# A change to a kernel

A Trainium2 kernel in raw Bass. Each change is traced through the code before it is run; then its result is given, and at the end why.

## The inputs

From the reference program:

~~~python
D_MODEL = 1024
BATCH = 1
SEQ = 512
DEPTH = 2
N_MIXERS = 2
EPS = 1e-6
BLOCK = 128
SWA_HEADS = 16
SWA_KV_HEADS = 2
SWA_HEAD_DIM = 64
WINDOW = 128
SWA_GROUP = SWA_HEADS // SWA_KV_HEADS
SWA_QKV_DIM = (SWA_HEADS + 2 * SWA_KV_HEADS) * SWA_HEAD_DIM
DIFF_HEADS = 8
DIFF_HEAD_DIM = 64
DIFF_QKV_DIM = 3 * DIFF_HEADS * 2 * DIFF_HEAD_DIM
D_FF = 2816
CONV_WIDTH = 3
N_A_LAYERS = (DEPTH + 1) // 2
N_B_LAYERS = DEPTH // 2
kernel_name = "hybrid_swa_sink_diffattn_alibi_convffn"
_drawn_inputs = setup_inputs
def setup_inputs(seed: int = 0) -> dict:
    key = jax.random.key(seed)
    ks = jax.random.split(key, 24)
    f32 = jnp.float32
    def nrm(k, shape, scale):
        return jax.random.normal(k, shape, f32) * scale
    def gain(k, shape):
        return 1.0 + 0.02 * jax.random.normal(k, shape, f32)
    return {
        "x": jax.random.normal(ks[0], (BATCH, SEQ, D_MODEL), f32),
        "mix_pre_g": gain(ks[1], (DEPTH, D_MODEL)),
        "mix_post_g": gain(ks[2], (DEPTH, D_MODEL)),
        "ffn_pre_g": gain(ks[3], (DEPTH, D_MODEL)),
        "ffn_post_g": gain(ks[4], (DEPTH, D_MODEL)),
        "swa_w_qkv": nrm(ks[5], (N_A_LAYERS, D_MODEL, SWA_QKV_DIM), D_MODEL ** -0.5),
        "swa_sinks": nrm(ks[6], (N_A_LAYERS, SWA_HEADS), 1.0),
        "swa_w_o": nrm(ks[7], (N_A_LAYERS, SWA_HEADS * SWA_HEAD_DIM, D_MODEL),
                        (SWA_HEADS * SWA_HEAD_DIM) ** -0.5),
        "diff_w_qkv": nrm(ks[8], (N_B_LAYERS, D_MODEL, DIFF_QKV_DIM), D_MODEL ** -0.5),
        "diff_lam_q1": nrm(ks[9], (N_B_LAYERS, DIFF_HEAD_DIM), 0.1),
        "diff_lam_k1": nrm(ks[10], (N_B_LAYERS, DIFF_HEAD_DIM), 0.1),
        "diff_lam_q2": nrm(ks[11], (N_B_LAYERS, DIFF_HEAD_DIM), 0.1),
        "diff_lam_k2": nrm(ks[12], (N_B_LAYERS, DIFF_HEAD_DIM), 0.1),
        "diff_subln_g": gain(ks[13], (N_B_LAYERS, 2 * DIFF_HEAD_DIM)),
        "diff_w_o": nrm(ks[14], (N_B_LAYERS, DIFF_HEADS * 2 * DIFF_HEAD_DIM, D_MODEL),
                         (DIFF_HEADS * 2 * DIFF_HEAD_DIM) ** -0.5),
        "ffn_w_up": nrm(ks[15], (DEPTH, D_MODEL, 2 * D_FF), D_MODEL ** -0.5),
        "ffn_conv_w": nrm(ks[16], (DEPTH, CONV_WIDTH, 2 * D_FF), CONV_WIDTH ** -0.5),
        "ffn_conv_b": nrm(ks[17], (DEPTH, 2 * D_FF), 0.01),
        "ffn_w_down": nrm(ks[18], (DEPTH, D_FF, D_MODEL), D_FF ** -0.5),
    }
def setup_inputs(seed=0):
    import zlib
    import numpy as np
    out = dict(_drawn_inputs(seed))
    spreads = {}
    factors = {'ffn_post_g': 3.284,
     'diff_lam_q1': 20.456,
     'diff_lam_k1': 49.253,
     'diff_subln_g': 40.024,
     'ffn_conv_b': 4.377,
     'diff_lam_q2': 8.0,
     'diff_lam_k2': 8.0}
    for name, (base, spread) in spreads.items():
        noise = np.random.default_rng([zlib.crc32(name.encode()), seed]).standard_normal(out[name].shape)
        drawn = base * np.exp(spread * noise) if base else spread * noise
        out[name] = __import__('jax').numpy.asarray(drawn.astype(out[name].dtype))
    for name, factor in factors.items():
        out[name] = (out[name] * factor).astype(out[name].dtype)
    return out
~~~

## The kernel

This version passes the check below. Parts that the changes do not touch are left out, as marked.

~~~python
import math
from contextlib import ExitStack
import concourse.bass as bass
from concourse import mybir
ALU = mybir.AluOpType
ACT = mybir.ActivationFunctionType
F32 = mybir.dt.float32
F32R = mybir.dt.float32r
P = 128
EPS = 1e-6
BANK = 512
HI, LO = 0, 1
RING = 4
MASKED = -1e37
FLT_MAX = 3.4028234663852886e38
def build(nc, x, mix_pre_g, mix_post_g, ffn_pre_g, ffn_post_g, swa_w_qkv, swa_sinks, swa_w_o,
          diff_w_qkv, diff_lam_q1, diff_lam_k1, diff_lam_q2, diff_lam_k2, diff_subln_g, diff_w_o,
          ffn_w_up, ffn_conv_w, ffn_conv_b, ffn_w_down, out):
    _, S, D = x.shape
    KD = D // P
    TT = S // P
    DH = 64
    SWA_H = swa_sinks.shape[1]
    SWA_G = 2
    DIFF_H = D // (2 * DH)
    FF = ffn_w_down.shape[1]
    KF = FF // P
    TAPS = ffn_conv_w.shape[1]
    STEPS = SWA_H // SWA_G
    assert (S, D, STEPS, DIFF_H, KD, TT) == (512, 1024, 8, 8, 8, 4) and KF % 2 == 0 and TAPS == 3
    UCOLS = KD * P
    LAMBDA_INIT = 0.8 - 0.6 * math.exp(-0.3 * 1)
# ... lines 33 to 36 left out
        first = len(units)
        units.extend([None] * n)
        return first
    U_QKV = [0, 0]
    U_WO, U_UP, U_DOWN = [0, 0], [0, 0], [0, 0]
    U_QKV[0] = stage_units(2 + STEPS)
    U_WO[0] = stage_units(KD)
    U_UP[0] = stage_units(2 * KF)
    U_DOWN[0] = stage_units(KF)
    U_V1 = stage_units(8)
    U_QKV[1] = stage_units(2 * DIFF_H)
    U_WO[1] = stage_units(KD)
    U_UP[1] = stage_units(2 * KF)
# ... lines 50 to 67 left out
    with ExitStack() as ctx:
        top = [(nc.sbuf_base + 31) // 32 * 32]
        def place(name, cols, dt, at=None):
            off = top[0] if at is None else at
            t = nc.alloc_sbuf_tensor_at(name, [P, cols], dt, offset=off)
            if at is None:
                top[0] += cols * 4
            return t, off + cols * 4
# ... lines 76 to 82 left out
        oT_t, e = place("oT", 2 * KD * S, F32R, at=region)
        wo_aside_t, attn = place("wo_aside", 4 * 2 * UCOLS, F32R, at=e)
        gpost_t, e = place("gain_post", D, F32, at=region_end)
        gpre_t, e = place("gain_pre", D, F32, at=e)
        yg_t, e = place("branch", D, F32, at=e)
        xs_t, e = place("x_scaled", D, F32, at=e)
        junk_t, e = place("squares", D, F32, at=e)
        assert e <= nc.sbuf_usable_end, (e, nc.sbuf_usable_end)
        conv_t, e = place("conv", 2 * 2 * S, F32, at=region_end)
        prod_t, e = place("gated", 2 * S, F32, at=e)
        rows_t, e = place("conv_rows", 2 * (TAPS + 1) * P, F32, at=attn)
        lamv_t, e = place("lambda_vectors", 4 * DH, F32, at=e)
        k0_t, e = place("kT0", S, F32, at=attn)
        v0_t, e = place("v0", S, F32, at=e)
        vT0_t, e = place("vT0", S, F32, at=e)
        q0_t, e = place("qT0", S, F32, at=e)
        p0_t, e = place("probs0", 8 * 2 * WIN, F32, at=e)
        at0_t, e = place("probsT0", 14 * P, F32, at=e)
        on0_t, e = place("o0", S, F32, at=e)
        assert e <= region_end + 4 * D
        bias0_t, e = place("alibi0", 4 * 2 * WIN, F32, at=region_end + 8 * D)
# ... lines 104 to 110 left out
        on1_t, e = place("o1", S, F32, at=e)
        oc1_t, e = place("o1_clamped", S, F32, at=e)
        bias1_t, e = place("alibi1", S, F32, at=e)
        assert e <= nc.sbuf_usable_end, (e, nc.sbuf_usable_end)
        hT = hT_t[:, :].rearrange("p (s k t) -> p s k t", s=2, k=KD)
# ... lines 116 to 119 left out
        actT = actT_t[:, :].rearrange("p (s k t) -> p s k t", s=2, k=KF)
        oT = oT_t[:, :].rearrange("p (s k t) -> p s k t", s=2, k=KD)
        conv = conv_t[:, :].rearrange("p (b s t) -> p b s t", b=2, s=2)
        prod = prod_t[:, :].rearrange("p (b t) -> p b t", b=2)
        conv_rows = rows_t[0:2 * KF, :].rearrange("c (l w p) -> c l w p", l=2, p=P)
        lamv = lamv_t[:, :].rearrange("p (a d) -> p a d", a=4)
# ... lines 126 to 138 left out
        ident = small(P)
        conv_c = small(2 * (TAPS + 1) * 2 * KF).rearrange("p (l w c) -> p l w c", l=2, w=TAPS + 1)
        sinks = small(SWA_H)
        neg_sinks = small(SWA_H)
        subln = small(1)
        sub_gain = small(1)
        minus_half = small(TT)
        lam_sums = small(2)
# ... lines 147 to 159 left out
        recips = small(8)
# ... lines 161 to 166 left out
        r_o = small(4)
        ps_t = ctx.enter_context(nc.psum_tensor("ps", [P, 8 * BANK], F32))
        ps = ps_t[:, :].rearrange("p (b n) -> p b n", b=8)
        U_BANK, S_BANK, T_BANK, O_BANK = 0, 2, 5, 7
        NS, NT = 3, 2
# ... lines 172 to 174 left out
        small_landed = sem("small_landed")
# ... lines 176 to 180 left out
        w_lo = sem("w_lo")
        unit_used = sem("unit_used")
# ... lines 183 to 185 left out
        lam_step = sem("lam_step")
# ... lines 187 to 196 left out
        x_scaled = sem("x_scaled")
        x_turned = sem("x_turned")
        h_hi = sem("h_hi")
        h_lo = sem("h_lo")
        qk_out = sem("qk_out")
# ... lines 202 to 208 left out
        recip = sem("recip")
# ... lines 210 to 214 left out
        pv_done = sem("pv_done")
        o_clamped = sem("o_clamped")
        o_sq = sem("o_sq")
        o_norm_step = sem("o_norm_step")
        o_ready = sem("o_ready")
        o_turned = sem("o_turned")
        oT_hi = sem("oT_hi")
        oT_lo = sem("oT_lo")
# ... lines 223 to 225 left out
        conv_done = sem("conv_done")
# ... lines 227 to 230 left out
        NORMS = 5
        QK0 = [0, 2 + STEPS]
# ... lines 233 to 251 left out
        def score_cols(l, blocks, which):
            at = 0
# ... lines 254 to 261 left out
        def tiles_before(s):
            return TT * s
# ... lines 264 to 270 left out
        def wait_product(eng, s, m):
            if m < TT - 1:
                eng.wait_ge(y_ready, (TT - 1) * (s - 1) + m + 1)
# ... lines 274 to 279 stand in the diff
        @block.sync
        def _(sp):
            def free_raw(u):
                if u >= RING:
                    sp.wait_ge(w_lo, u - RING + 1)
            def load(u, dst, src):
                sp.dma_start(dst, src).then_inc(raw_landed[u % RING], 16)
            def whole(u, shape_k=KD):
                return raw[:, u % RING, :].rearrange("p (k n) -> p k n", k=shape_k)
            def load_gains(s):
                if s > 0:
                    sp.dma_start(gpost_t[:, :], post_gain(s).broadcast_to([P, D])).then_inc(gain_post_landed, 16)
                if s < NORMS - 1:
                    sp.dma_start(gpre_t[:, :], pre_gain(s).broadcast_to([P, D])).then_inc(gain_pre_landed, 16)
            def load_qkv0(c):
                u = U_QKV[0] + c
                free_raw(u)
                if c < 2:
                    col = SWA_H * DH + c * P
                    load(u, whole(u), qkv0_v[:, :, col:col + P])
                else:
                    for g in range(SWA_G):
                        col = (g * STEPS + c - 2) * DH
                        load(u, whole(u)[:, :, g * DH:(g + 1) * DH], qkv0_v[:, :, col:col + DH])
            for m in range(TT):
# ... lines 305 to 311 stand in the diff
                free_raw(u)
                for g in range(SWA_G):
                    load(u, raw[g * DH:(g + 1) * DH, u % RING, :], wo0_v[g, k])
            for l in range(2):
                if l == 1:
                    for c in range(8):
                        u = U_V1 + c
# ... lines 319 to 431 left out
        def w_parts(u):
            if held_aside(u):
                return wo_aside[:, (u - U_WO[0 if u < U_V1 else 1]) % 4, :, :]
            return w_ring[:, ring_index[u] % RING, :, :]
# ... lines 436 to 439 left out
        def _(act):
# ... lines 441 to 449 left out
            def split_hi(u):
                act.wait_ge(raw_landed[u % RING], landed(u))
                free_w(act, u)
                nc.scalar.activation(w_parts(u)[:, HI, :], raw[:, u % RING, :], ACT.Copy).then_inc(w_hi, 1)
            def branch_square(s, m):
                wait_product(act, s, m)
                if m:
                    act.wait_ge(x_sq if s < NORMS - 1 else y_sq,
                                tiles_before(s) + m if s < NORMS - 1 else 2 * (y_before(s) + m))
                for half in range(2):
                    if half:
                        act.wait_ge(y_gained, 2 * (y_before(s) + m) + 1)
                        act.wait_ge(y_sq, 2 * (y_before(s) + m) + 1)
                    nc.scalar.activation(junk_t[:, half * BANK:(half + 1) * BANK], ps[:, 2 * m + half, :], ACT.Square,
                                         scale=D ** -0.5,
                                         accum_out=ss_y[:, 2 * m + half:2 * m + half + 1]).then_inc(y_sq, 1)
            def x_square(s, m):
                if s == 0:
                    act.wait_ge(x_landed[m], 16)
                    if m:
                        act.wait_ge(x_sq, m)
                else:
                    act.wait_ge(y_sq, 2 * (y_before(s) + m) + 2)
                    act.wait_ge(x_new, y_before(s) + m + 1)
                nc.scalar.activation(junk_t[:, :], xr[:, m, :], ACT.Square, scale=D ** -0.5,
                                     accum_out=ss_x[:, m:m + 1]).then_inc(x_sq, 1)
            def hT_hi(s, m):
# ... lines 477 to 496 stand in the diff
            def exp_blocks(l, i):
                order = [b for bank in BLOCKS[l] for b in bank]
                for e, (m, n) in enumerate(order):
                    act.wait_ge(scored, 8 * (STEPS * l + i) + e + 1)
                    if e == 0 and l + i > 0:
                        act.wait_ge(recip, STEPS * l + i)
# ... lines 503 to 506 left out
            def oT_hi_part(l, i):
                act.wait_ge(o_turned, STEPS * l + i + 1)
                if l == 0:
                    ins = nc.scalar.activation(oT[:, HI, i, :], ps[:, O_BANK, :], ACT.Copy)
                else:
                    ins = nc.scalar.activation(oT[:, HI, i, :], ps[:, O_BANK, :], ACT.Identity, bias=0.0, scale=sub_gain)
                ins.then_inc(oT_hi, 1)
            def probsT_out(l, i):
                dst = probsT0 if l == 0 else probsT1
                for g in range(NGRP[l]):
                    n = T0[l] + NGRP[l] * i + g
                    act.wait_ge(t_ready, n + 1)
# ... lines 519 to 525 stand in the diff
            split_hi(5)
            copy_out(0, 2, U_QKV[0] + 2, q0_t[:, :])
            split_hi(6)
            act.wait_ge(lam_step, 2)
            nc.scalar.activation(lam_exps, lam_sums, ACT.Exp).then_inc(lam_exp, 1)
            for i in range(STEPS):
                exp_blocks(0, i)
                if i:
                    act.wait_ge(denoms, i)
                for g in range(SWA_G):
# ... lines 536 to 552 stand in the diff
                    c, val = j // 2, j % 2
                    act.wait_ge(unit_used, it * 4 + (U_UP[l] + j + 1))
                    if not first:
                        act.wait_ge(gated, it * 2 + (KF * l + c - 1))
                    col = val * KF + c
                    w_last = conv_c[:, l, TAPS - 1, :]
# ... lines 559 to 562 left out
                def gelu(it, c):
                    act.wait_ge(conv_done, it * 4 + (2 * KF * l + 2 * c + 1))
# ... lines 565 to 569 left out
                def split_ahead(it, j):
                    u = U_UP[l] + j
                    act.wait_ge(raw_landed[u % RING], it * 16 + landed(u + RING))
                    act.wait_ge(unit_used, it * 4 + (u + 1))
                    nc.scalar.activation(w_parts(u)[:, HI, :], raw[:, u % RING, :], ACT.Copy).then_inc(w_hi, 1)
# ... lines 575 to 583 left out
                with act.Fori(1, KF // 2) as it:
                    pair(it, False)
# ... lines 586 to 596 stand in the diff
                    act.wait_ge(unit_used, U_V1 + c + 1)
                    for m in range(TT):
                        nc.scalar.activation(v1[:, m, (c // 4) * BANK:(c // 4 + 1) * BANK],
                                             ps[:, c // 4 * 4 + m, :], ACT.Copy).then_inc(v_out, 1)
            uq = U_QKV[1]
            copy_out(1, 0, uq, q1_t[:, :])
# ... lines 603 to 605 left out
            def o_squares(h):
                act.wait_ge(o_clamped, h + 1)
                if h:
                    act.wait_ge(o_norm_step, 5 * h)
                for n in range(TT):
                    a = oc1_t[:, n * P:(n + 1) * P]
# ... lines 612 to 647 stand in the diff
                nc.vector.tensor_tensor(p[:, LO, :], raw[:, u % RING, :], p[:, HI, :].bitcast(F32),
                                        ALU.subtract).then_inc(w_lo, 1)
            def branch_gain(s, m):
                wait_product(dve, s, m)
                if m == 0:
                    dve.wait_ge(gain_post_landed, 16 * s)
                else:
                    dve.wait_ge(x_new, y_before(s) + m)
                for half in (1, 0):
                    if half == 0:
                        dve.wait_ge(y_sq, 2 * (y_before(s) + m) + 1)
                    cols = slice(half * BANK, (half + 1) * BANK)
                    nc.vector.tensor_tensor(yg_t[:, cols], ps[:, 2 * m + half, :], gpost_t[:, cols],
                                            ALU.mult).then_inc(y_gained, 1)
            def update_x(s, m):
                n = y_before(s) + m + 1
                dve.wait_ge(y_gained, 2 * n)
                dve.wait_ge(y_rs, n)
                nc.vector.scalar_tensor_tensor(out=xr[:, m, :], in0=yg_t[:, :], scalar=r_y[:, m:m + 1],
                                               in1=xr[:, m, :], op0=ALU.mult, op1=ALU.add).then_inc(x_new, 1)
            def scale_x(s, m):
                n = tiles_before(s) + m + 1
                if m == 0:
                    dve.wait_ge(gain_pre_landed, 16 * (s + 1))
                if s == 0:
                    dve.wait_ge(x_landed[m], 16)
                else:
                    dve.wait_ge(x_new, y_before(s) + m + 1)
                if n > 1:
                    dve.wait_ge(x_turned, n - 1)
                dve.wait_ge(x_rs, n)
                nc.vector.scalar_tensor_tensor(out=xs_t[:, :], in0=xr[:, m, :], scalar=r_x[:, m:m + 1],
                                               in1=gpre_t[:, :], op0=ALU.mult, op1=ALU.mult).then_inc(x_scaled, 1)
            def hT_lo(s, m):
                dve.wait_ge(h_hi, tiles_before(s) + m + 1)
# ... lines 683 to 704 stand in the diff
                    n_bank = S0[l] + i * len(BLOCKS[l]) + b
                    dve.wait_ge(scores_ready, n_bank + 1)
                    for w, (m, n) in enumerate(blocks):
# ... lines 708 to 726 left out
            def oT_lo_part(l, i):
                dve.wait_ge(oT_hi, STEPS * l + i + 1)
                hi = oT[:, HI, i, :].bitcast(F32)
                if l == 0:
                    ins = nc.vector.tensor_tensor(oT[:, LO, i, :], ps[:, O_BANK, :], hi, ALU.subtract)
                else:
# ... lines 733 to 739 stand in the diff
            for u in (4, 5, 6):
                split_lo(u)
            dve.wait_ge(v_turned, 1)
            nc.vector.tensor_copy(v0_t[:, :], ps[:, O_BANK, :]).then_inc(v_out, 1)
            dve.wait_ge(lam_exp, 1)
            lam_op(nc.vector.tensor_tensor(lam_diff, lam_exps[:, 1:2], lam_exps[:, 0:1], ALU.subtract))
# ... lines 746 to 755 stand in the diff
                dve.wait_ge(sink_exp, 2 * (i + 1))
                if i:
                    dve.wait_ge(recip, i)
                nc.vector.tensor_tensor(denom, sums, sink_exps, ALU.add).then_inc(denoms, 1)
                dve.wait_ge(denoms, i + 1)
                if i:
# ... lines 762 to 780 stand in the diff
                    c, val = j // 2, j % 2
                    col = val * KF + c
                    dve.wait_ge(conv_first, it * 4 + (2 * KF * l + j + 1))
                    for t, s_ in ((1, conv_mid), (0, conv_done)):
                        back = TAPS - 1 - t
# ... lines 786 to 788 left out
                        nc.vector.scalar_tensor_tensor(
                            out=conv[:, c, val, back:S], in0=ps[:, j, 0:S - back],
                            scalar=wt[:, bass.ds(it * 2 + col, 1)],
                            in1=conv[:, c, val, back:S], op0=ALU.mult, op1=ALU.add).then_inc(s_, 1)
# ... lines 793 to 821 left out
                with dve.Fori(1, KF // 2) as it:
                    pair(it, False)
# ... lines 824 to 846 stand in the diff
                nc.vector.reciprocal(recips, sums).then_inc(recip, 1)
                dve.wait_ge(recip, STEPS + h + 1)
                nc.vector.tensor_scalar(lam_recips, recips[:, TT:2 * TT], neg_lam, None, ALU.mult).then_inc(lam_recip, 1)
                dve.wait_ge(lam_recip, h + 1)
                if h + 1 < DIFF_H:
                    split_lo(uq + 6 + 2 * h)
                for n in range(TT):
                    dve.wait_ge(map1_scaled, 4 * h + n + 1)
                    a = probs_of(1, 0, n)
# ... lines 856 to 879 stand in the diff
                for n, (ws, as_) in enumerate(((HI, HI), (HI, LO), (LO, HI))):
# ... lines 881 to 906 stand in the diff
                for b, blocks in enumerate(BLOCKS[l]):
                    n_bank = S0[l] + i * len(BLOCKS[l]) + b
                    if n_bank >= S0[l] + NS:
                        pe.wait_ge(scored, blocks_through(n_bank - NS + 1))
                    for w, (m, n) in enumerate(blocks):
# ... lines 912 to 914 left out
                        mm = nc.tensor.matmul(ps[:, S_BANK + n_bank % NS, lo:hi], q[r, n * P:(n + 1) * P],
                                              k[r, j * P:j * P + hi - lo], start=True, stop=True)
                    mm.then_inc(scores_ready, 1)
            def turn_probs(l, i):
                for g in range(NGRP[l]):
# ... lines 920 to 922 left out
                    for b, (m, n, j) in enumerate(TURNS[l][4 * g:4 * g + 4]):
# ... lines 924 to 928 left out
                        mm = nc.tensor.transpose(ps[:, T_BANK + n_grp % NT, b * P:(b + 1) * P],
                                                 probs_of(l, m, n, a, a + 1), ident)
                    mm.then_inc(t_ready, 1)
            def probs_v(l, i):
# ... lines 933 to 935 left out
                for n in range(TT):
                    for m in range(SWA_G if l == 0 else 1):
                        j0, nj = keys_of(l, n)
                        for j in range(j0, j0 + nj):
                            b = turned[(m, n, j)]
                            pe.wait_ge(t_taken, T0[l] + NGRP[l] * i + b // 4 + 1)
                            if l == 0:
                                dst = ps[:, O_BANK, n * P + m * DH:n * P + (m + 1) * DH]
                                lhs, rhs = probsT0[:, b, :], v0[:, j, m * DH:(m + 1) * DH]
                            else:
                                dst = ps[:, O_BANK, n * P:(n + 1) * P]
                                lhs, rhs = probsT1[:, b, :], v1[:, j, i * P:(i + 1) * P]
                            mm = nc.tensor.matmul(dst, lhs, rhs, start=j == j0, stop=j == j0 + nj - 1)
                mm.then_inc(pv_done, 1)
            def turn_o(l, i):
                pe.wait_ge(o_ready, STEPS * l + i + 1)
                src = on0_t if l == 0 else on1_t
                for n in range(TT):
                    mm = nc.tensor.transpose(ps[:, O_BANK, n * P:(n + 1) * P], src[:, n * P:(n + 1) * P], ident)
                mm.then_inc(o_turned, 1)
            def token_rows(m, k, u, acts, ks, release):
                p = w_parts(u)
                for half in range(2):
                    mm = three_passes(ps[:, 2 * m + half, :], lambda s: p[:, s, half * BANK:(half + 1) * BANK],
                                      lambda s: acts[:, s, k, m * P:(m + 1) * P], k == 0, k == ks - 1, False)
                if release:
# ... lines 962 to 1021 stand in the diff
            for j in range(TT):
                mm = nc.tensor.transpose(ps[:, O_BANK, j * P:(j + 1) * P], vT0_t[:, j * P:(j + 1) * P], ident)
# ... lines 1024 to 1078 stand in the diff
def kernel(**inputs):
    import numpy as np
    import concourse.bacc as bacc
# ... lines 1082 to 1093 left out
~~~

## The check

Each version is built for the chip and then run in the instruction-level simulator with its race detector on. The run must end, and the outputs must be finite and agree with the reference within bounds. A version can fail by a data race, a semaphore race, a deadlock, NaN or inf, wrong values, a read of memory that it has not written, or a refusal by the build. The simulator fills memory that was never written with NaN and refuses most reads of bytes that still belong to an earlier tile.

## Change 1, to the kernel above

~~~diff
--- before.py
+++ after.py
@@ -274,6 +274,17 @@
             else:
                 last = U_WO if s % 2 else U_DOWN
                 eng.wait_ge(unit_used, last[(s - 1) // 2] + (KD if s % 2 else KF))
+        def tail_plan(s, next_unit):
+            y, n, x, h = "ynxh"
+            u = [("s", next_unit + c) for c in range(4)] if next_unit is not None else []
+            if s == 0:
+                return [(x, 0), (x, 1), (h, 0), u[0], (x, 2), (h, 1), u[1], (x, 3), (h, 2), (h, 3), u[2], u[3]]
+            plan = [(y, 0), (n, 0), (x, 0), (y, 1), (n, 1), (h, 0), (x, 1), (y, 2), (n, 2), (h, 1), (x, 2)]
+            if s == NORMS - 1:
+                return [step for m in range(TT) for step in ((y, m), (n, m))]
+            if s % 2:
+                return plan[:10] + [(x, 2)] + u[:2] + [(h, 2)] + u[2:] + [(y, 3), (n, 3), (x, 3), (h, 3)]
+            return plan + [u[0], (y, 3), u[1], (n, 3), u[2], (x, 3), (h, 2), u[3], (h, 3)]
         def y_banks(m):
             return ps_t[:, 2 * m * BANK:(2 * m + 2) * BANK]
         block = ctx.enter_context(nc.Block())
@@ -305,7 +316,8 @@
                 sp.dma_start(xr[:, m, :], x_v[m]).then_inc(x_landed[m], 16)
                 if m == 0:
                     load_gains(0)
-            for c in range(2 + STEPS):
+                load_qkv0(m)
+            for c in range(TT, 2 + STEPS):
                 load_qkv0(c)
             for k in range(KD):
                 u = U_WO[0] + k
@@ -477,20 +489,13 @@
                 act.wait_ge(x_turned, tiles_before(s) + m + 1)
                 nc.scalar.activation(hT[:, HI, :, m * P:(m + 1) * P],
                                      y_banks(m).rearrange("p (k t) -> p k t", k=KD), ACT.Copy).then_inc(h_hi, 1)
-            def norm_tail(s, extra):
-                for m in range(TT):
-                    for u in extra[m]:
-                        split_hi(u)
-                    if s:
-                        branch_square(s, m)
-                    if s < NORMS - 1:
-                        if m:
-                            hT_hi(s, m - 1)
-                        x_square(s, m)
-                if s < NORMS - 1:
-                    hT_hi(s, TT - 1)
-                for u in extra[TT]:
-                    split_hi(u)
+            def norm_tail(s, next_unit=None):
+                act_does = {"y": branch_square, "x": x_square, "h": hT_hi}
+                for what, n in tail_plan(s, next_unit):
+                    if what == "s":
+                        split_hi(n)
+                    elif what in act_does:
+                        act_does[what](s, n)
             def copy_out(l, j, u, dst):
                 act.wait_ge(unit_used, u + 1)
                 nc.scalar.activation(dst, ps[:, U_BANK + j % 2, :], ACT.Copy).then_inc(qk_out, 1)
@@ -519,7 +524,7 @@
                     b = min(4 * g + 4, len(TURNS[l]))
                     nc.scalar.activation(dst[:, 4 * g:b, :].rearrange("p b q -> p (b q)"),
                                          ps[:, T_BANK + n % NT, 0:(b - 4 * g) * P], ACT.Copy).then_inc(t_taken, 1)
-            norm_tail(0, [[], [], [0], [1], [2, 3]])
+            norm_tail(0, 0)
             copy_out(0, 0, U_QKV[0], k0_t[:, :])
             split_hi(4)
             copy_out(0, 1, U_QKV[0] + 1, vT0_t[:, :])
@@ -536,17 +541,16 @@
                     head = g * STEPS + i
                     nc.scalar.activation(sink_exps[:, g * TT:(g + 1) * TT], neg_max[:, g * TT:(g + 1) * TT],
                                          ACT.Exp, bias=sinks[:, head:head + 1], scale=1.0).then_inc(sink_exp, 1)
+                if i + 1 == STEPS:
+                    for u in range(U_WO[0] + 4, U_WO[0] + KD):
+                        split_hi(u)
                 if i:
                     oT_hi_part(0, i - 1)
                 if i + 1 < STEPS:
                     copy_out(0, 3 + i, U_QKV[0] + 3 + i, q0_t[:, :])
+                probsT_out(0, i)
+                if i + 1 < STEPS:
                     split_hi(7 + i)
-                else:
-                    for u in range(U_WO[0] + 4, U_WO[0] + 6):
-                        split_hi(u)
-                probsT_out(0, i)
-            for u in range(U_WO[0] + 6, U_WO[0] + KD):
-                split_hi(u)
             oT_hi_part(0, STEPS - 1)
             def ffn(l):
                 def unit_step(it, j, first):
@@ -586,11 +590,9 @@
                 hi_part(KF // 2 - 1, 1, 1)
                 for u in range(U_DOWN[l], U_DOWN[l] + KF - RING):
                     split_hi(u + RING)
-            u = U_UP[0]
-            norm_tail(1, [[], [], [], [u, u + 1, u + 2, u + 3], []])
+            norm_tail(1, U_UP[0])
             ffn(0)
-            u = U_V1
-            norm_tail(2, [[], [], [], [u, u + 1], [u + 2, u + 3]])
+            norm_tail(2, U_V1)
             for c in range(8):
                 split_hi(U_V1 + c + 4)
                 if c % 4 == 3:
@@ -612,36 +614,28 @@
                     nc.scalar.activation(a, a, ACT.Square, scale=1.0 / 16, accum_out=ss_o[:, n:n + 1]).then_inc(o_sq, 1)
             for h in range(DIFF_H):
                 exp_blocks(1, h)
+                if h:
+                    o_squares(h - 1)
                 if h + 1 < DIFF_H:
                     copy_out(1, 2 * h + 2, uq + 2 * h + 2, q1_t[:, :])
                     split_hi(uq + 6 + 2 * h)
                     if h:
                         oT_hi_part(1, h - 1)
                     copy_out(1, 2 * h + 3, uq + 2 * h + 3, k1_t[:, :])
-                    split_hi(uq + 7 + 2 * h)
                 else:
-                    oT_hi_part(1, h - 1)
                     for u in range(U_WO[1] + 4, U_WO[1] + KD):
                         split_hi(u)
+                    oT_hi_part(1, h - 1)
                 probsT_out(1, h)
-                o_squares(h)
+                if h + 1 < DIFF_H:
+                    split_hi(uq + 7 + 2 * h)
+            o_squares(DIFF_H - 1)
             oT_hi_part(1, DIFF_H - 1)
-            u = U_UP[1]
-            norm_tail(3, [[], [], [], [u, u + 1, u + 2, u + 3], []])
+            norm_tail(3, U_UP[1])
             ffn(1)
-            norm_tail(4, [[]] * 5)
+            norm_tail(4)
         @block.vector
         def _(dve):
-            dve.wait_ge(small_landed, 16 * 10)
-            lam_n = [0]
-            def lam_op(ins):
-                lam_n[0] += 1
-                ins.then_inc(lam_step, 1)
-            for a in range(2):
-                lam_op(nc.vector.tensor_tensor_reduce(lamv[:, 2 * a, :], lamv[:, 2 * a, :], lamv[:, 2 * a + 1, :],
-                                                      1.0, 0.0, ALU.mult, ALU.add, lam_sums[:, a:a + 1]))
-            lam_op(nc.vector.tensor_scalar(sub_gain, subln, 1.0 - LAMBDA_INIT, None, ALU.mult))
-            lam_op(nc.vector.tensor_scalar(neg_sinks, sinks, -1.0, None, ALU.mult))
             def split_lo(u):
                 dve.wait_ge(w_hi, u + 1)
                 p = w_parts(u)
@@ -683,22 +677,13 @@
                 cols = slice(m * P, (m + 1) * P)
                 nc.vector.tensor_tensor(hT[:, LO, :, cols], y_banks(m).rearrange("p (k t) -> p k t", k=KD),
                                         hT[:, HI, :, cols].bitcast(F32), ALU.subtract).then_inc(h_lo, 1)
-            def norm_tail(s, extra):
-                for m in range(TT):
-                    for u in extra[m]:
-                        split_lo(u)
-                    if s:
-                        branch_gain(s, m)
-                    if m and s < NORMS - 1:
-                        hT_lo(s, m - 1)
-                    if s:
-                        update_x(s, m)
-                    if s < NORMS - 1:
-                        scale_x(s, m)
-                if s < NORMS - 1:
-                    hT_lo(s, TT - 1)
-                for u in extra[TT]:
-                    split_lo(u)
+            def norm_tail(s, next_unit=None):
+                dve_does = {"y": branch_gain, "n": update_x, "x": scale_x, "h": hT_lo}
+                for what, n in tail_plan(s, next_unit):
+                    if what == "s":
+                        split_lo(n)
+                    else:
+                        dve_does[what](s, n)
             def bias_scores(l, i):
                 e = 0
                 for b, blocks in enumerate(BLOCKS[l]):
@@ -733,7 +718,17 @@
                     ins = nc.vector.scalar_tensor_tensor(out=oT[:, LO, i, :], in0=ps[:, O_BANK, :], scalar=sub_gain,
                                                          in1=hi, op0=ALU.mult, op1=ALU.subtract)
                 ins.then_inc(oT_lo, 1)
-            norm_tail(0, [[], [], [0], [1], [2, 3]])
+            norm_tail(0, 0)
+            dve.wait_ge(small_landed, 16 * 10)
+            lam_n = [0]
+            def lam_op(ins):
+                lam_n[0] += 1
+                ins.then_inc(lam_step, 1)
+            for a in range(2):
+                lam_op(nc.vector.tensor_tensor_reduce(lamv[:, 2 * a, :], lamv[:, 2 * a, :], lamv[:, 2 * a + 1, :],
+                                                      1.0, 0.0, ALU.mult, ALU.add, lam_sums[:, a:a + 1]))
+            lam_op(nc.vector.tensor_scalar(sub_gain, subln, 1.0 - LAMBDA_INIT, None, ALU.mult))
+            lam_op(nc.vector.tensor_scalar(neg_sinks, sinks, -1.0, None, ALU.mult))
             dve.wait_ge(rows_turned, 1)
             nc.vector.tensor_copy(conv_c.rearrange("p l w c -> p (l w c)"),
                                   ps[:, O_BANK, 0:2 * (TAPS + 1) * 2 * KF]).then_inc(conv_c_ready, 1)
@@ -746,10 +741,20 @@
             dve.wait_ge(lam_step, 5)
             lam_op(nc.vector.tensor_scalar(neg_lam, lam_diff, -LAMBDA_INIT, None, ALU.add))
             dve.wait_ge(lam_step, 6)
+            def output0(i):
+                dve.wait_ge(recip, i + 1)
+                dve.wait_ge(pv_done, i + 1)
+                if i:
+                    dve.wait_ge(o_turned, i)
+                nc.vector.tensor_tensor(
+                    on0_t[:, :].rearrange("p (n g d) -> p n g d", n=TT, g=SWA_G),
+                    ps[:, O_BANK, :].rearrange("p (n g d) -> p n g d", n=TT, g=SWA_G),
+                    recips.rearrange("p (g n) -> p n g", g=SWA_G).unsqueeze(3).broadcast_to([P, TT, SWA_G, DH]),
+                    ALU.mult).then_inc(o_ready, 1)
             for i in range(STEPS):
                 bias_scores(0, i)
                 if i:
-                    oT_lo_part(0, i - 1)
+                    output0(i - 1)
                 if i + 1 < STEPS:
                     split_lo(7 + i)
                 dve.wait_ge(exps, 8 * (i + 1))
@@ -762,19 +767,11 @@
                     dve.wait_ge(o_ready, i)
                 nc.vector.reciprocal(recips, denom).then_inc(recip, 1)
                 if i + 1 == STEPS:
-                    for u in range(U_WO[0] + 4, U_WO[0] + 6):
+                    for u in range(U_WO[0] + 4, U_WO[0] + KD):
                         split_lo(u)
-                dve.wait_ge(recip, i + 1)
-                dve.wait_ge(pv_done, i + 1)
                 if i:
-                    dve.wait_ge(o_turned, i)
-                nc.vector.tensor_tensor(
-                    on0_t[:, :].rearrange("p (n g d) -> p n g d", n=TT, g=SWA_G),
-                    ps[:, O_BANK, :].rearrange("p (n g d) -> p n g d", n=TT, g=SWA_G),
-                    recips.rearrange("p (g n) -> p n g", g=SWA_G).unsqueeze(3).broadcast_to([P, TT, SWA_G, DH]),
-                    ALU.mult).then_inc(o_ready, 1)
-            for u in range(U_WO[0] + 6, U_WO[0] + KD):
-                split_lo(u)
+                    oT_lo_part(0, i - 1)
+            output0(STEPS - 1)
             oT_lo_part(0, STEPS - 1)
             def ffn(l):
                 def taps(it, j):
@@ -824,23 +821,30 @@
                 lo_part(KF // 2 - 1, 1, 1)
                 for u in range(U_DOWN[l], U_DOWN[l] + KF - RING):
                     split_lo(u + RING)
-            u = U_UP[0]
-            norm_tail(1, [[], [], [], [u, u + 1, u + 2, u + 3], []])
+            norm_tail(1, U_UP[0])
             ffn(0)
-            u = U_V1
-            norm_tail(2, [[], [], [], [u, u + 1], [u + 2, u + 3]])
+            norm_tail(2, U_V1)
             for c in range(8):
                 split_lo(U_V1 + c + 4)
             uq = U_QKV[1]
             split_lo(uq + 4)
             split_lo(uq + 5)
+            def clamp(h):
+                dve.wait_ge(pv_done, STEPS + h + 1)
+                if h:
+                    dve.wait_ge(o_sq, 4 * h)
+                nc.vector.tensor_scalar(oc1_t[:, :], ps[:, O_BANK, :], 1.9e19, -1.9e19, ALU.min, ALU.max).then_inc(o_clamped, 1)
+            def output1(h):
+                dve.wait_ge(o_norm_step, 5 * (h + 1))
+                if h:
+                    dve.wait_ge(o_turned, STEPS + h)
+                nc.vector.tensor_tensor(
+                    on1_t[:, :].rearrange("p (n d) -> p n d", n=TT), ps[:, O_BANK, :].rearrange("p (n d) -> p n d", n=TT),
+                    r_o.unsqueeze(2).broadcast_to([P, TT, P]), ALU.mult).then_inc(o_ready, 1)
             for h in range(DIFF_H):
                 bias_scores(1, h)
                 if h:
-                    dve.wait_ge(o_norm_step, 5 * h)
-                    if h > 1:
-                        dve.wait_ge(o_turned, STEPS + h - 1)
-                    head_out(nc, dve, on1_t, ps, O_BANK, r_o, TT, P, o_ready)
+                    clamp(h - 1)
                 dve.wait_ge(exps, 8 * (STEPS + h + 1))
                 if h:
                     dve.wait_ge(mixed, 4 * h)
@@ -856,24 +860,19 @@
                     nc.vector.scalar_tensor_tensor(out=a, in0=probs_of(1, 1, n), scalar=lam_recips[:, n:n + 1],
                                                    in1=a, op0=ALU.mult, op1=ALU.add).then_inc(mixed, 1)
                 if h:
+                    output1(h - 1)
+                    if h + 1 == DIFF_H:
+                        for u in range(U_WO[1] + 4, U_WO[1] + KD):
+                            split_lo(u)
                     oT_lo_part(1, h - 1)
                 if h + 1 < DIFF_H:
                     split_lo(uq + 7 + 2 * h)
-                else:
-                    for u in range(U_WO[1] + 4, U_WO[1] + KD):
-                        split_lo(u)
-                dve.wait_ge(pv_done, STEPS + h + 1)
-                if h:
-                    dve.wait_ge(o_sq, 4 * h)
-                nc.vector.tensor_scalar(oc1_t[:, :], ps[:, O_BANK, :], 1.9e19, -1.9e19, ALU.min, ALU.max).then_inc(o_clamped, 1)
-            dve.wait_ge(o_norm_step, 5 * DIFF_H)
-            dve.wait_ge(o_turned, STEPS + DIFF_H - 1)
-            head_out(nc, dve, on1_t, ps, O_BANK, r_o, TT, P, o_ready)
+            clamp(DIFF_H - 1)
+            output1(DIFF_H - 1)
             oT_lo_part(1, DIFF_H - 1)
-            u = U_UP[1]
-            norm_tail(3, [[], [], [], [u, u + 1, u + 2, u + 3], []])
+            norm_tail(3, U_UP[1])
             ffn(1)
-            norm_tail(4, [[]] * 5)
+            norm_tail(4)
         @block.tensor
         def _(pe):
             def three_passes(dst, w_of, a_of, first, last, weights_stay):
@@ -881,26 +880,41 @@
                     stay, move = (w_of(ws), a_of(as_)) if weights_stay else (a_of(ws), w_of(as_))
                     mm = nc.tensor.matmul(dst, stay, move, start=first and n == 0, stop=last and n == 2)
                 return mm
-            def turn_x(s):
-                for m in range(TT):
-                    pe.wait_ge(x_scaled, tiles_before(s) + m + 1)
-                    for k in range(KD):
-                        mm = nc.tensor.transpose(y_banks(m)[:, k * P:(k + 1) * P], xs_t[:, k * P:(k + 1) * P], ident)
-                    mm.then_inc(x_turned, 1)
-            def unit_product(u, bank, mid=None):
+            def turn_x(s, m):
+                pe.wait_ge(x_scaled, tiles_before(s) + m + 1)
+                for k in range(KD):
+                    mm = nc.tensor.transpose(y_banks(m)[:, k * P:(k + 1) * P], xs_t[:, k * P:(k + 1) * P], ident)
+                mm.then_inc(x_turned, 1)
+            def first_units(s, first, n, banks, turns):
+                half_cols = S // 2
+                for half in range(2):
+                    pe.wait_ge(h_lo, tiles_before(s) + 2 * half + 2)
+                    for c in range(n):
+                        u, p = first + c, w_parts(first + c)
+                        pe.wait_ge(w_lo, u + 1)
+                        t = slice(half * half_cols, (half + 1) * half_cols)
+                        for k in range(KD):
+                            mm = three_passes(ps[:, banks[c], t], lambda w: p[:, w, k * P:(k + 1) * P],
+                                              lambda a: hT[:, a, k, t], k == 0, k == KD - 1, True)
+                        if half:
+                            mm.then_inc(unit_used, 1)
+                        else:
+                            for m in turns[c]:
+                                turn_x(s, m)
+            def unit_product(u, bank, between={}):
                 p = w_parts(u)
                 for k in range(KD):
-                    if k == KD // 2 and mid:
-                        mid()
+                    if k in between:
+                        between[k]()
                     mm = three_passes(ps[:, bank, :], lambda s, k=k: p[:, s, k * P:(k + 1) * P],
                                       lambda s, k=k: hT[:, s, k, :], k == 0, k == KD - 1, True)
                 mm.then_inc(unit_used, 1)
-            def qk_unit(l, j, mid=None):
+            def qk_unit(l, j, between={}):
                 u = U_QKV[l] + j
                 pe.wait_ge(w_lo, u + 1)
                 if j >= 2:
                     pe.wait_ge(qk_out, QK0[l] + j - 1)
-                unit_product(u, U_BANK + j % 2, mid)
+                unit_product(u, U_BANK + j % 2, between)
             def scores(l, i):
                 q, k = (q0_t, k0_t) if l == 0 else (q1_t, k1_t)
                 pe.wait_ge(qk_out, QK0[l] + (3 + i if l == 0 else 2 * i + 2))
@@ -962,60 +976,69 @@
                     mm.then_inc(unit_used, 1)
                 if k == ks - 1 and not release:
                     mm.then_inc(y_ready, 1)
-            def w_o(l):
-                for k in range(KD - 1):
-                    pe.wait_ge(w_lo, U_WO[l] + k + 1)
-                    if k == 0:
-                        pe.wait_ge(qk_out, QK0[l] + (10 if l == 0 else 16))
-                        pe.wait_ge(oT_lo, STEPS * l + STEPS - 1)
-                    token_rows(0, k, U_WO[l] + k, oT, KD, False)
-                turn_o(l, STEPS - 1)
+            def w_o_chunk(l, m, k):
+                pe.wait_ge(w_lo, U_WO[l] + k + 1)
+                pe.wait_ge(oT_lo, STEPS * l + k + 1)
+                token_rows(m, k, U_WO[l] + k, oT, KD, m == TT - 1)
+            def last_step_and_w_o(l):
+                last = STEPS - 1
+                pe.wait_ge(qk_out, QK0[l] + (10 if l == 0 else 16))
+                for k in range(4):
+                    w_o_chunk(l, 0, k)
+                turn_o(l, last - 1)
+                for k in range(4, 6):
+                    w_o_chunk(l, 0, k)
+                turn_probs(l, last)
+                w_o_chunk(l, 0, 6)
+                probs_v(l, last)
                 pe.wait_ge(scored, 8 * STEPS * (l + 1))
-                for k in range(KD - 1):
-                    token_rows(1, k, U_WO[l] + k, oT, KD, False)
-                pe.wait_ge(oT_lo, STEPS * (l + 1))
-                pe.wait_ge(w_lo, U_WO[l] + KD)
-                for m in range(2):
-                    token_rows(m, KD - 1, U_WO[l] + KD - 1, oT, KD, False)
+                for k in range(last):
+                    w_o_chunk(l, 1, k)
+                turn_o(l, last)
                 pe.wait_ge(t_taken, T0[l] + NGRP[l] * STEPS)
-                for m in (2, 3):
-                    for k in range(KD):
-                        token_rows(m, k, U_WO[l] + k, oT, KD, m == TT - 1)
+                for k in range(last):
+                    w_o_chunk(l, 2, k)
+                for m in range(3):
+                    w_o_chunk(l, m, last)
+                s = 2 * l + 1
+                for k in range(KD):
+                    w_o_chunk(l, 3, k)
+                    for at, m in ((4, 0), (6, 1)):
+                        if k == at:
+                            turn_x(s, m)
             def ffn(l):
-                pe.wait_ge(h_lo, tiles_before(2 * l + 2))
-                def quad(it, first):
+                s = 2 * l + 1
+                first_units(s, U_UP[l], 4, [0, 1, 2, 3], [[2], [], [3], []])
+                with pe.Fori(1, KF // 2) as it:
                     for j in range(4):
                         pe.wait_ge(w_lo, it * 4 + (U_UP[l] + j + 1))
-                        if not first:
-                            pe.wait_ge(conv_done, it * 4 + (2 * KF * l + j - 3))
+                        pe.wait_ge(conv_done, it * 4 + (2 * KF * l + j - 3))
                         unit_product(U_UP[l] + j, j)
-                quad(0, True)
-                with pe.Fori(1, KF // 2) as it:
-                    quad(it, False)
                 for k in range(KF - RING):
                     u = U_DOWN[l] + k
                     pe.wait_ge(w_lo, u + 1)
                     pe.wait_ge(act_lo, KF * l + k + 1)
-                    if k == 0:
-                        pe.wait_ge(conv_done, 2 * KF * (l + 1))
-                    for m in range(TT):
-                        token_rows(m, k, u, actT, KF, m == TT - 1)
+                    for m in (2, 3, 0, 1):
+                        if k == 0 and m == 0:
+                            pe.wait_ge(conv_done, 2 * KF * (l + 1))
+                        token_rows(m, k, u, actT, KF, m == 1)
                 pe.wait_ge(w_lo, U_DOWN[l] + KF)
                 pe.wait_ge(act_lo, KF * (l + 1))
                 for m in range(TT):
-                    for k in range(KF - RING, KF):
+                    for n, k in enumerate(range(KF - RING, KF)):
                         token_rows(m, k, U_DOWN[l] + k, actT, KF, m == TT - 1)
+                        if l == 0 and n == 1 and m >= 2:
+                            turn_x(2, m - 2)
             pe.wait_ge(const_made, 3)
-            turn_x(0)
+            turn_x(0, 0)
+            turn_x(0, 1)
+            first_units(0, 0, 2, [0, 1], [[2], [3]])
             pe.wait_ge(small_landed, 16 * 10)
-            pe.wait_ge(h_lo, TT)
             for i in range(2):
                 for w in range(TAPS + 1):
                     c = (i * (TAPS + 1) + w) * 2 * KF
                     mm = nc.tensor.transpose(ps[:, O_BANK, c:c + 2 * KF], conv_rows[:, i, w, :], ident[0:2 * KF, 0:2 * KF])
             mm.then_inc(rows_turned, 1)
-            qk_unit(0, 0)
-            qk_unit(0, 1)
             qk_unit(0, 2)
             pe.wait_ge(qk_out, 2)
             pe.wait_ge(conv_c_ready, 1)
@@ -1024,55 +1047,42 @@
             mm.then_inc(v_turned, 1)
             scores(0, 0)
             pe.wait_ge(v_out, 1)
-            for i in range(STEPS):
-                after = (lambda: turn_o(0, i - 1)) if i else None
-                if i + 1 < STEPS:
-                    qk_unit(0, 3 + i, after)
-                else:
-                    after()
+            for i in range(STEPS - 1):
+                qk_unit(0, 3 + i, {KD - 2: lambda: turn_o(0, i - 1)} if i else {})
                 turn_probs(0, i)
+                scores(0, i + 1)
                 probs_v(0, i)
-                if i + 1 < STEPS:
-                    scores(0, i + 1)
-            w_o(0)
-            turn_x(1)
+            last_step_and_w_o(0)
             ffn(0)
-            turn_x(2)
-            pe.wait_ge(h_lo, tiles_before(3))
             for half in range(2):
-                for c in range(4):
-                    u = U_V1 + 4 * half + c
-                    pe.wait_ge(w_lo, u + 1)
-                    p = w_parts(u)
-                    for kk in range(2):
-                        k = 2 * c + kk
-                        for m in range(TT):
-                            mm = three_passes(ps[:, 4 * half + m, :], lambda s: p[:, s, kk * BANK:(kk + 1) * BANK],
-                                              lambda s: hT[:, s, k, m * P:(m + 1) * P], k == 0, k == KD - 1, False)
-                    mm.then_inc(unit_used, 1)
+                for tiles in (((0, 1), (2, 3)) if half == 0 else ((0, 1, 2, 3),)):
+                    pe.wait_ge(h_lo, tiles_before(2) + tiles[-1] + 1)
+                    for c in range(4):
+                        u = U_V1 + 4 * half + c
+                        pe.wait_ge(w_lo, u + 1)
+                        p = w_parts(u)
+                        for kk in range(2):
+                            k = 2 * c + kk
+                            for m in tiles:
+                                mm = three_passes(ps[:, 4 * half + m, :], lambda w: p[:, w, kk * BANK:(kk + 1) * BANK],
+                                                  lambda a: hT[:, a, k, m * P:(m + 1) * P], k == 0, k == KD - 1, False)
+                        if tiles[-1] == TT - 1:
+                            mm.then_inc(unit_used, 1)
+                        elif c in (0, 2):
+                            turn_x(2, 2 + c // 2)
             pe.wait_ge(v_out, 1 + 4)
             qk_unit(1, 0)
             qk_unit(1, 1)
             pe.wait_ge(v_out, 1 + 8)
             scores(1, 0)
-            for h in range(DIFF_H):
-                if h + 1 < DIFF_H:
-                    qk_unit(1, 2 * h + 2)
-                if h:
-                    turn_o(1, h - 1)
-                if h + 1 < DIFF_H:
-                    qk_unit(1, 2 * h + 3)
+            for h in range(DIFF_H - 1):
+                qk_unit(1, 2 * h + 2)
+                qk_unit(1, 2 * h + 3, {KD // 2: lambda: turn_o(1, h - 1)} if h else {})
                 turn_probs(1, h)
+                scores(1, h + 1)
                 probs_v(1, h)
-                if h + 1 < DIFF_H:
-                    scores(1, h + 1)
-            w_o(1)
-            turn_x(3)
+            last_step_and_w_o(1)
             ffn(1)
-def head_out(nc, dve, dst, ps, bank, factors, tiles, width, done):
-    nc.vector.tensor_tensor(
-        dst[:, :].rearrange("p (n d) -> p n d", n=tiles), ps[:, bank, :].rearrange("p (n d) -> p n d", n=tiles),
-        factors.unsqueeze(2).broadcast_to([P, tiles, width]), ALU.mult).then_inc(done, 1)
 _INS = ['x', 'mix_pre_g', 'mix_post_g', 'ffn_pre_g', 'ffn_post_g', 'swa_w_qkv', 'swa_sinks', 'swa_w_o', 'diff_w_qkv',
         'diff_lam_q1', 'diff_lam_k1', 'diff_lam_q2', 'diff_lam_k2', 'diff_subln_g', 'diff_w_o', 'ffn_w_up',
         'ffn_conv_w', 'ffn_conv_b', 'ffn_w_down']
~~~

### Trace

1. The diff in order.
- `tail_plan` is added: it gives the order of the y, n, x, h and s steps.
- Sync issues `load_qkv0(m)` between the x loads.
- ACT `norm_tail` follows the plan. In the layer 0 and layer 1 steps, the splits, `oT_hi_part`, `probsT_out` and `o_squares` move.
- DVE: the `small_landed` wait and the four lambda and sink operations move from the block's start to after `norm_tail(0, 0)`. `output0`, `clamp` and `output1` are split out and delayed.
- PE: `turn_x` works per tile. `first_units` computes units in two 256-column halves. The conv-row transposes move behind the first two units. `last_step_and_w_o` replaces `w_o`. The layer 1 value products are split by tiles, and `scores` moves before `probs_v`.

2. Sync ring. Units 0 to 3 need no `free_raw`, since `u >= RING` is false. Each goes to its own slot and semaphore `raw_landed[u % RING]`. `range(TT, 2 + STEPS)` takes up from 4, so no unit is lost or doubled.

3. Tail 0: can the engines block each other? The plan is x0 x1 h0 u0 x2 h1 u1 x3 h2 h3 u2 u3.
- PE does turn 0 (banks 0 and 1) and turn 1 (banks 2 and 3), then waits `h_lo >= 2` and `w_lo >= 1`.
- DVE x1 needs `x_turned >= 1` and x2 needs `x_turned >= 2`. Both turns come before PE's wait.
- h1 raises `h_lo` to 2. PE then runs unit 0 on columns 0 to 255 of bank 0 and issues turn 2. x3 needs `x_turned >= 3`, which turn 2 supplies.
- u1 comes before x3 in the plan, so unit 1 and then turn 3 (banks 6 and 7) can run. h3 gives `h_lo = 4`, and the second half runs.
The chain moves forward.

4. PSUM in `first_units`. Does `start` in the second half spoil the first? The Trainium skill's PSUM page says that `first_mm` clears written bits over the bank, not data. The first half's group is already complete, so its sums stand. Banks 0 and 1 were read by h0 and banks 2 and 3 by h1 before `h_lo >= 2`, so reuse is ordered.

5. Which waits went with the moved PE block? Formerly PE ran `small_landed`, `h_lo`, the transposes of `conv_rows`, and only then `qk_unit(0, 0)` and `qk_unit(0, 1)`. `unit_used = 1` therefore came from a matmul issued behind those transposes. The tensor engine page says matmuls start and complete in program order, so `unit_used >= 1` implied that `conv_rows` had been read. Now `first_units(0, 0, 2, [0, 1], ...)` ends each unit's second half with `mm.then_inc(unit_used, 1)`, and the transposes follow. The implication is gone.

6. Does anything else write those bytes? Addresses relative to `attn`:
- `rows_t`: 2 * 4 * 128 columns, bytes 0 to 4095.
- `lamv_t`: 256 columns, bytes 4096 to 5119.
- `k0_t`: placed `at=attn`, 512 columns, bytes 0 to 2047.
- `v0_t`: bytes 2048 to 4095.
- `vT0_t`: bytes 4096 to 6143.
`k0_t` therefore shares bytes with `conv_rows` layer 0 (4 * 128 * 4 = 2048 bytes, exactly), on partitions 0 to 43. `vT0_t` covers all of `lamv`.

7. Who writes `k0_t`, and after what? ACT runs `norm_tail(0, 0)` and directly `copy_out(0, 0, U_QKV[0], k0_t[:, :])`, which is `act.wait_ge(unit_used, u + 1)` with u = 0, then the activation. `unit_used` reaches 1 at the last matmul of unit 0's second half. PE still has unit 1's second half, the wait `small_landed >= 160`, and then the transposes reading `conv_rows[:, 0, w, :]`. ACT's earlier waits in the tail are `raw_landed`, `x_turned`, `x_rs`-style steps and `free_w`. None can follow `rows_turned`, because PE raises that only afterwards and needs ACT's h3 first. So the write to `k0_t` and the PE read are unordered. ACT has no printed wait on `small_landed` here either, so the DMA filling `conv_rows` appears unordered with the write as well; ACT's opening lines 441 to 449 are left out, but a wait on the load there would not order PE's read.

8. Could DVE order it indirectly? DVE waits `rows_turned` only after its own tail and lambda operations. ACT's `copy_out(0, 0)` waits on no DVE increment newer than the h_lo that PE consumed. The question of step 7 is not closed.

9. `lamv`. Formerly the reductions were DVE's first instructions, ahead of every `h_lo`. Now they follow `split_lo(3)`. ACT's `copy_out(0, 1, ..., vT0_t[:, :])` waits `unit_used >= 2`, and between them stands only `split_hi(4)`. Its `free_w` line is left out, but a slot's release by unit 0 says nothing of the lambda reductions. The reductions read and write `lamv[:, 2 * a, :]`, while ACT writes the same bytes. ACT's `lam_step` wait comes later, after `split_hi(6)`. This is a second race of the same kind.

10. Tail 1, m = 0 to 3. y1 needs `x_sq` + 1, given by x0. y3 needs + 3, and x2 stands before it. `turn_x(1, 0)` at k = 4 waits for x0, whose chain includes both reads of banks 0 and 1. `turn_x(1, 1)` at k = 6 needs x1, which needs h0 and turn 0. Accumulation stays in banks 6 and 7. That holds.

11. Last attention step of layer 0. The loop ends with i = 6, having issued `scores(0, 7)` and `probs_v(0, 6)`. Chunks 0 to 3 need `oT_lo` up to 4, and the loop turned outputs 0 to 5, so 6 are available. `turn_o(0, 6)` needs `output0(6)`, which needs `pv_done = 7`, already issued. Chunks 4 and 5 need `w_lo` of the splits made after reciprocal 7, which needs only scores 7. Chunk 6 needs `oT_lo = 7`, supplied after those splits. No cycle appears.

12. Layer 1: `clamp(h - 1)` waits `pv_done` for h - 1, issued before. `output1(h - 1)` waits on norm steps fed by `o_squares(h - 1)`, which ACT issues after `exp_blocks(1, h)`, and DVE's `bias_scores(1, h)` stands before it. That order advances. The sync waits for later gain loads are left out.

13. Weighing. The missing order in steps 5 to 9 lies near the start and is independent of timing: no chain links ACT's writes to `k0_t` and `vT0_t` with PE's read of `conv_rows` or DVE's use of `lamv`. Wrong conv taps could follow on some schedules, but the detector should report the unordered accesses first. The forecast is a data race in SBUF, first on the bytes shared by `k0_t` and `conv_rows`.

Verdict before the run: it fails with a data race (chance of passing: 4 in 100).

### Result

The version failed with a data race.

~~~text
RaceCondition: Single-core race (core 0)
WRITE(kT0_66) without proper synchronization with prior op WRITE(conv_rows_64) that updates small_landed to 112, but this WRITE only waited on small_landed >= 0. The prior op is SDMA packets on HWDGE queue of Activation (qActDynamicHW) engines 0,1,2,3,4,5,6,7,8,9,10 (#6 on engine 0).
Prior Instruction I-787 : ACT DMACopy out=[dt.float32@conv_rows_64_set:[[1024, 44], [128, 3], [1, 128]]] in=[dt.float32@in_ffn_conv_w_dram_set:[[128, 44], [5632, 3], [1, 128]]] queue=qActDynamicHW mode=Copy oob_is_err=True cce_op=AluOpType.bypass single_packet=False ant_dge_precooked=True  update:S[small_landed]+=16
Current Instruction I-819 : ACT Activation wait:S[unit_used]>=1 out=[dt.float32@kT0_66_set:[[512, 128], [1, 512]]] in=[dt.float32@ps_set:[[4096, 128], [1, 512]], 0, 1, 0] func=ActivationFunctionType.Copy  update:S[qk_out]++1
~~~

## Trying a fix

Steps 5 to 7 found this fault: `kT0_66` is `k0_t`, and I-819 waits only for `unit_used` 1, so neither the `conv_rows_64` load I-787 (`small_landed` to 112) nor PE's read precedes it. `rows_turned` supplies both. Step 9's twin, `vT0_t` over `lamv`, needs `lam_step` 2.

~~~diff
--- before.py
+++ after.py
@@ -526,6 +526,8 @@
                                          ps[:, T_BANK + n % NT, 0:(b - 4 * g) * P], ACT.Copy).then_inc(t_taken, 1)
             norm_tail(0, 0)
+            act.wait_ge(rows_turned, 1)
             copy_out(0, 0, U_QKV[0], k0_t[:, :])
             split_hi(4)
+            act.wait_ge(lam_step, 2)
             copy_out(0, 1, U_QKV[0] + 1, vT0_t[:, :])
             split_hi(5)
~~~

PE raises `rows_turned` after waiting `small_landed` 160 and reading `conv_rows`; DVE's second lambda reduction raises `lam_step` to 2. Both now precede the overwriting copies. Neither wait closes a cycle: PE needs only the finished tail, the reductions need no later ACT work, and `qk_unit(0, 2)` comes after the transposes. The remaining risk is a race elsewhere in the reordered kernel, such as against the left-out bias or gain writers, that this early stop hid. Chance of passing: 77 in 100.

The patched version passed the check.

The run confirms that the patched version passes; it was not run on a chip. The patch cures both overwrites, though no run tested the `lam_step` wait alone. It gives up ACT's copy of `k0_t` overlapping the conv-row transposes. Moving PE's transposes back ahead of `first_units` would not mend `lamv`. "PE needs only the finished tail" is false: PE also waits `small_landed` 160 before the transposes.

## Why change 1 failed

In this kernel, buffers that share bytes need a chain of waits from the earlier fill and read to the overwrite; the placements and the message show it. Before the change, PE's wait for the loads stood ahead of `qk_unit(0, 0)`, and DVE's stood ahead of any `h_lo`, so the unit count implied both. A chip would be exposed too: a late load overwrites keys, or PE turns keys as conv weights (not run).

The trace in hindsight. Steps 5 to 7 decided it. Step 11 is false where it says of reciprocal 7 "which needs only scores 7". At i = 7 it also stands behind `dve.wait_ge(o_ready, i)`, so it needs `output0(6)`, hence `pv_done` 7 and `o_turned` 6. Both are issued earlier, so no cycle follows. The message settles step 7's doubt about lines 441 to 449: no ACT wait on `small_landed` covers the write. Step 9's second race, `vT0_t` on `lamv`, is sound in the code though not reported; the patched version closes it with its own wait. Step 9 left `free_w` unseen. Step 7's list of ACT's waits in the tail is also inexact: the printed ones are on `x_landed`, `x_sq`, `x_turned` and `raw_landed`, while the printed wait on `x_rs` is DVE's in `scale_x`. Its conclusion stands.

To carry over. When work on an engine is moved ahead of a wait for a load, or that wait and the reads behind it are moved later, list every wait elsewhere that relied on the old order through a shared counter, and check every buffer that shares any byte with the loaded one, whatever its offset.
